# A change to a kernel

A Trainium2 kernel in Tile. Each change is traced through the code before it is run; then its result is given, and at the end why.

## The inputs

From the reference program:

~~~python
D_MODEL = 1024
BATCH = 1
SEQ = 512
DEPTH = 1
HEAD_DIM = 64
ROPE_THETA = 10000.0
NORM_EPS = 1e-6
NEG_INF = -1e30
DIFF_HEADS = 4
DIFF_V_DIM = 2 * HEAD_DIM
DIFF_WIDTH = DIFF_HEADS * DIFF_V_DIM
Q_BLOCK = 128
NSA_HEADS = 8
NSA_KV_GROUPS = 2
NSA_HEADS_PER_GROUP = NSA_HEADS // NSA_KV_GROUPS
NSA_WIDTH = NSA_HEADS * HEAD_DIM
KV_COLS = NSA_KV_GROUPS * HEAD_DIM
CMP_BLOCK = 32
CMP_STRIDE = 16
CMP_HIDDEN = 4 * HEAD_DIM
SLC_BLOCK = 64
SLC_TOPK = 16
WINDOW = 512
NSA_Q_BLOCK = 64
N_BRANCHES = 3
MIX_WIDTH = DIFF_WIDTH + NSA_WIDTH
IN_COLS = 2 * DIFF_HEADS * 2 * HEAD_DIM + DIFF_WIDTH + NSA_WIDTH + 6 * KV_COLS + NSA_HEADS * N_BRANCHES
D_FF = ((8 * D_MODEL + 3 * 256 - 1) // (3 * 256)) * 256
DEPTH_2 = 2
N_EVEN = (DEPTH_2 + 1) // 2
N_ODD = DEPTH_2 // 2
D_CONV_A = D_MODEL // 2
N_FOX_HEADS = (D_MODEL // 2) // HEAD_DIM
D_FOX = N_FOX_HEADS * HEAD_DIM
SHORT_CONV_WIDTH = 3
CONFORMER_CONV_WIDTH = 31
BLOCK_Q = 128
_FF_RAW = -(-8 * D_MODEL // 3)
OFF_GB = 0
def setup_inputs(seed=0):
    out = dict(first_inputs(seed))
    for name, value in second_inputs(seed + 1).items():
        if name != "x":
            out[name + "_2"] = value
    return out
def setup_inputs(seed=0):
    import zlib
    import numpy as np
    out = dict(_drawn_inputs(seed))
    spreads = {}
    factors = {'lambda_q2': 8.0,
     'k_cmp_pos': 8.0,
     'b_pw1_2': 5.798,
     'b_dw_2': 3.237,
     'ln_b_2': 6.635,
     'b_pw2_2': 3.814}
    for name, (base, spread) in spreads.items():
        noise = np.random.default_rng([zlib.crc32(name.encode()), seed]).standard_normal(out[name].shape)
        drawn = base * np.exp(spread * noise) if base else spread * noise
        out[name] = jnp.asarray(drawn.astype(out[name].dtype))
    for name, factor in factors.items():
        out[name] = (out[name] * factor).astype(out[name].dtype)
    return out
~~~

## The kernel

This version passes the check below. Parts that the changes do not touch are left out, as marked.

~~~python
from contextlib import ExitStack
from itertools import chain
import numpy as np
import concourse.bass as bass
import concourse.tile as tile
from concourse import mybir
from concourse._compat import with_exitstack
F32 = mybir.dt.float32
F32R = mybir.dt.float32r
BF16 = mybir.dt.bfloat16
AF = mybir.ActivationFunctionType
ALU = mybir.AluOpType
AX = mybir.AxisListType.X
MUL, ADD, SUB = ALU.mult, ALU.add, ALU.subtract
P = 128
S = 512
D = 1024
KC = D // P
DFF = 2816
NH = DFF // P
THIRDS = ((0, 8), (8, 8), (16, 6))
EPS = 1e-6
LN_EPS = 1e-5
NEG = -1e30
NC = 31
TAPS = 31
DQ, DK, DV, NQ, CK, CV, SK, SV, WK, WV, GT = (
# ... lines 28 to 45 left out
UNITS = _unit_list()
COLS = {}
def _col(name, n):
    COLS[name] = (sum(w for _, w in COLS.values()), n)
for _n in ("attn_pre", "attn_post", "ffn_pre", "ffn_post", "mix_pre0", "mix_post0", "ffn_pre0",
           "ffn_post0", "mix_pre1", "mix_post1", "ffn_pre1", "ffn_post1", "b_dw", "ln_g", "ln_b", "b_pw2"):
    _col(_n, 8)
_col("b_pw1", 16)
_col("w_dw", 8 * TAPS)
_col("w_short", 12)
_col("subln", 1)
_col("b_f", 8)
_col("lam", 256)
_col("pos", 32)
NCOLS = sum(w for _, w in COLS.values())
CONST = {}
for _n, _w in (("causal", 128), ("tri", 128), ("bm", 4), ("rowok", 16), ("cmpmask", 512),
               ("cos", 512), ("sin", 512)):
    CONST[_n] = (sum(w for _, w in CONST.values()), _w)
NCONST = sum(w for _, w in CONST.values())
NPT1 = 1
L1_WANT = (0.5,) * 9 + (0.75,) * 6 + (0, 0) + (1.05,)
L2_WANT = (2.3,)
NPE = (7,) * 5 + (16, 16, 12)
NPOOL = (10,) * 5 + (8, 8, 8)
NSUM = 6
NLATE = 5
CB = 9
NDIAG = max(NPE)
@with_exitstack
def kernel_body(ctx: ExitStack, tc: tile.TileContext, xT, cols_d, const_d, cw2_d, wts, outT):
    nc = tc.nc
    from concourse.masks import make_identity
    ctx.enter_context(tc.manual_schedule(engines={mybir.EngineType.PE}))
    constp = ctx.enter_context(tc.tile_pool(name="const", bufs=1))
    blkp = ctx.enter_context(tc.tile_pool(name="blk", bufs=12))
    rawp = ctx.enter_context(tc.tile_pool(name="raw", bufs=3))
    whp = ctx.enter_context(tc.tile_pool(name="wh", bufs=3))
    tmpp = ctx.enter_context(tc.tile_pool(name="tmp", bufs=7))
    smp = ctx.enter_context(tc.tile_pool(name="sm", bufs=8))
    statp = ctx.enter_context(tc.tile_pool(name="stat", bufs=2))
    accp = ctx.enter_context(tc.tile_pool(name="accp", bufs=1))
    dramp = ctx.enter_context(tc.tile_pool(name="dram", bufs=1, space=bass.MemoryType.DRAM))
    psum = ctx.enter_context(tc.tile_pool(name="psb", bufs=5, space=bass.MemoryType.PSUM))
    psum_s = ctx.enter_context(tc.tile_pool(name="pss", bufs=3, space=bass.MemoryType.PSUM))
    def blk(dt=F32):
        return blkp.tile([P, 4, S], dt, name="B", tag="B")
    def tmp(dt=F32):
        return tmpp.tile([P, S], dt, name="t", tag="t")
    def small(n=16):
        return smp.tile([P, n], F32, name="sm", tag="sm%d" % n)
    def bank(tag="b"):
        return psum.tile([P, S], F32, name=tag, tag="b")
    def sbank():
        return psum_s.tile([P, S], F32, name="s", tag="s")
    FULL = slice(0, S)
    HALF = (slice(0, S // 2), slice(S // 2, S))
    cols = constp.tile([P, NCOLS], F32, name="cols")
    gain0 = constp.tile([P, 8], F32, name="gain0")
    nc.sync.dma_start(out=gain0, in_=cols_d[:, 0:8])
    ident = constp.tile([P, P], F32, name="ident")
    make_identity(nc, ident)
    identb = constp.tile([P, P], BF16, name="identb")
    nc.gpsimd.tensor_copy(identb, ident)
    ones = constp.tile([P, P], F32, name="ones")
    nc.gpsimd.memset(ones, 1.0)
    mhalf = constp.tile([P, 4], F32, name="mhalf")
    nc.gpsimd.memset(mhalf, -0.5)
    maskn = constp.tile([P, P], BF16, name="maskn")
    maskp = constp.tile([P, P], BF16, name="maskp")
    tri = constp.tile([P, P], F32, name="tri")
    def col(name, i=0, n=1):
        o = COLS[name][0] + i
        return cols[:, o:o + n]
    wpools = [whp]
    wcount = [0]
    def wload(key, n=1024, lo=None, pool=None):
        raw = rawp.tile([P, 1024], F32, name="raw", tag="raw")
        nc.sync.dma_start(out=raw[:, :n], in_=wts[UNITS[key], :, :n])
        if pool is None:
            pool = wpools[wcount[0] % len(wpools)]
            wcount[0] += 1
        hi = pool.tile([P, 1024], F32R, name="whi", tag="whi")
        lw = pool.tile([P, 1024], F32R, name="wlo", tag="wlo")
        nc.scalar.activation(hi[:, :n], raw[:, :n], AF.Copy)
        (lo or nc.vector).tensor_tensor(lw[:, :n], raw[:, :n], hi[:, :n].bitcast(F32), op=SUB)
        return hi, lw
    def mm3(out, terms, start=True, stop=True):
        n = len(terms)
        for k, (ah, al, bh, bl) in enumerate(terms):
            nc.tensor.matmul(out, al, bh, start=start and k == 0, stop=False)
            nc.tensor.matmul(out, ah, bl, start=False, stop=False)
            nc.tensor.matmul(out, ah, bh, start=False, stop=stop and k == n - 1)
    class Act:
        def __init__(self, nch=8):
            self.h = [blk(F32R) for _ in range((nch + 3) // 4)]
            self.l = [blk(F32R) for _ in range((nch + 3) // 4)]
        def hi(self, c, ts=FULL):
            return self.h[c // 4][:, c % 4, ts]
        def lo(self, c, ts=FULL):
            return self.l[c // 4][:, c % 4, ts]
        def put(self, c, src, scale=None, ts=FULL):
            hi, lo = self.hi(c, ts), self.lo(c, ts)
            if scale is None:
                nc.scalar.activation(hi, src, AF.Copy)
                nc.vector.tensor_tensor(lo, src, hi.bitcast(F32), op=SUB)
            else:
                nc.scalar.activation(hi, src, AF.Copy, scale=scale)
                nc.vector.scalar_tensor_tensor(lo, src, scale, hi.bitcast(F32), op0=MUL, op1=SUB)
    def unit_mm(ps, w, act, k0, nk, woff=0, start=True, stop=True, ts=FULL):
        hi, lo = w
        mm3(ps, [(hi[:, woff + j * P:woff + (j + 1) * P], lo[:, woff + j * P:woff + (j + 1) * P],
                  act.hi(k0 + j, ts), act.lo(k0 + j, ts)) for j in range(nk)], start, stop)
    def unit_gen(ps, w, act, nk=KC, k0=0, woff=0, step=1, ts=FULL):
        for j in range(0, nk, step):
            n = min(step, nk - j)
            unit_mm(ps, w, act, k0 + j, n, woff + j * P, j == 0, j + n == nk, ts)
            yield 0.65 * n * (ts.stop - ts.start) / S
    def token_gen(ps, act, i, wv, step, n):
        for k in range(0, KC, 2):
            token_mm(ps, act, i, wv, step, n, (k, k + 1))
            yield 0.65 * n / 256
    def run(gen):
        for _ in gen:
            pass
    class Weave:
        def __init__(self, fill):
            self.fill = fill
            self.credit = 0.0
            self.over = False
        def want(self, t):
            self.credit += t
            while self.credit > 0 and not self.over:
                c = next(self.fill, None)
                if c is None:
                    self.over = True
                else:
                    self.credit -= c
        def until(self, cond):
            while not cond() and not self.over:
                c = next(self.fill, None)
                if c is None:
                    self.over = True
                else:
                    self.credit -= c
    class Start:
        def __init__(self, keys, pools):
            self.w = [wload(k, pool=p) for k, p in zip(keys, pools)]
            self.ps = None
        def step(self, act, k, ts):
            if self.ps is None:
                self.ps = [bank("mm") if n < 3 else sbank() for n in range(len(self.w))]
            for w, ps in zip(self.w, self.ps):
                o = slice(k * P, (k + 1) * P)
                mm3(ps[:, ts], [(w[0][:, o], w[1][:, o], act.hi(k, ts), act.lo(k, ts))], k == 0, k == KC - 1)
    class Stat:
        def __init__(self):
            self.acc = accp.tile([P, S], F32, name="acc", tag="acc")
            self.n = {}
            self.extra = [[], []]
        def add(self, src, ts=FULL, last=False):
            key = ts.start, ts.stop
            if last:
                t = tmp()
                nc.scalar.activation(t[:, ts], src, AF.Square)
                for h in range(2):
                    if ts == FULL or ts == HALF[h]:
                        self.extra[h].append(t)
            elif not self.n.get("any") and not self.n.get(key):
                nc.scalar.activation(self.acc[:, ts], src, AF.Square)
            else:
                t = tmp()
                nc.scalar.activation(t[:, ts], src, AF.Square)
# ... lines 219 to 222 left out
    def colsum(srcs, tiles=range(4)):
        ps = sbank()
        for i in tiles:
            for k, s in enumerate(srcs):
                nc.tensor.matmul(ps[:, i:i + 1], s[:, i * P:(i + 1) * P], ones[:, 0:1],
                                 start=k == 0, stop=k == len(srcs) - 1)
        return ps
    def bcast(src, tiles=range(4)):
        ps = sbank()
        for i in tiles:
            nc.tensor.transpose(ps[:, i * P:(i + 1) * P], src[:, i:i + 1].to_broadcast([P, P]), ident)
        return ps
    class Rstd:
        def __init__(self, stat):
            self.stat = stat
            self.rc = statp.tile([P, 4], F32, name="rc", tag="rc")
            self.R = statp.tile([P, S], F32, name="R", tag="R")
        def one(self, h):
            t = slice(2 * h, 2 * h + 2)
            ps = colsum([self.stat.acc] + self.stat.extra[h], range(2 * h, 2 * h + 2))
            ms = small(4)
            nc.vector.tensor_scalar(ms[:, t], ps[:, t], 1.0 / D, EPS, op0=MUL, op1=ADD)
            nc.gpsimd.tensor_tensor(self.rc[:, t], ms[:, t], mhalf[:, t], op=ALU.pow)
        def two(self, h):
            pr = bcast(self.rc, range(2 * h, 2 * h + 2))
            nc.scalar.activation(self.R[:, HALF[h]], pr[:, HALF[h]], AF.Copy)
        def within(self, gen, n1, n2):
            n = 0
            for _ in gen:
                n += 1
                if n == n1:
                    self.one(0)
                    self.one(1)
                if n == n2:
                    self.two(0)
                    self.two(1)
# ... lines 259 to 263 left out
        def post(c, h):
            ts = HALF[h]
            x = xs[c // 4][:, c % 4, ts]
            t = tmp()
            nc.vector.scalar_tensor_tensor(t[:, ts], f[c // 4][:, c % 4, ts], col(gpost, c), rs.R[:, ts],
                                           op0=MUL, op1=MUL)
            (nc.gpsimd if c % 2 else nc.vector).tensor_tensor(x, x, t[:, ts], op=ADD)
            if gpre:
                act.put(c, x, scale=col(gpre, c), ts=ts)
                st.add(x, ts)
            else:
                nc.sync.dma_start(out=outT[c * P:(c + 1) * P, ts], in_=x)
        def go(c, h):
            if gpre:
                start.step(act, c, HALF[h])
# ... lines 279 to 303 left out
    def out_first(key, kh, act, f, lo=None):
        for mp in range(4):
            w = wload((key, kh, mp), lo=lo)
            for mi in range(2):
                m = mp * 2 + mi
                ps = bank("mm")
                yield from unit_gen(ps, w, act, 4, 0, mi * 512)
                nc.scalar.activation(f[m // 4][:, m % 4, :], ps, AF.Copy)
    def out_second(key, kh, act, f, xs, gpost, gpre, start_keys, start_pools):
        fst = Stat()
        tail = []
        for mp in range(4):
            w = wload((key, kh, mp), pool=whp)
            for mi in range(2):
                m = mp * 2 + mi
                def unit(ts, m=m, mi=mi, w=w):
                    ps = bank("mm")
                    fm = f[m // 4][:, m % 4, ts]
                    yield from unit_gen(ps[:, ts], w, act, 4, 0, mi * 512, ts=ts)
                    nc.vector.tensor_tensor(fm, ps[:, ts], fm, op=ADD)
                    fst.add(fm, ts, last=m == 7)
                if mp < 2:
                    run(unit(FULL))
                else:
                    tail.append(lambda h, unit=unit: unit(HALF[h]))
        return transition(tail, fst, f, xs, gpost, gpre, start_keys, start_pools)
    dscr = dramp.tile([8, 2, P, NDIAG * P], F32, name="dscr")
    def diag_jobs(pool):
        wsp = pool.tile([P, 2, 8 * TAPS], F32R, name="wsp")
# ... lines 333 to 346 left out
    def ffn(l, xs, start, act, st, gpost, gpre, start_keys, start_pools, extra=None):
        rs = Rstd(st)
        R = rs.R
        f = [blk() for _ in range(2)]
        fst = None
        tail = []
        jobs = diag_jobs(extra) if extra else iter(())
        def pair(j):
            res = []
            for n in ("fg", "fu"):
                w = wload((n, l, j))
                ps = bank("mm")
                yield from unit_gen(ps, w, act, step=2)
                res.append(ps)
            pairs[j] = res
        pairs = {j: start.ps[2 * j:2 * j + 2] for j in range(2)}
        rs.within(pair(2), 2, 4)
        for t, (j0, nj) in enumerate(THIRDS):
# ... lines 365 to 381 left out
            for m in range(KC):
                w = wload(("fd", l, t, m), nj * P, pool=whp if t == 2 and m >= 5 else None)
                def down(ts, m=m, w=w, hid=hid, nj=nj, t=t):
                    ps = bank("mm")
                    yield from unit_gen(ps[:, ts], w, hid, nj, ts=ts)
                    fm = f[m // 4][:, m % 4, ts]
                    if t == 0:
                        nc.scalar.activation(fm, ps[:, ts], AF.Copy)
                    else:
                        nc.vector.tensor_tensor(fm, ps[:, ts], fm, op=ADD)
                    if t == 2:
                        fst.add(fm, ts, last=m == 7)
                if t == 2 and m >= 5:
                    tail.append(lambda h, down=down: down(HALF[h]))
                else:
                    run(down(FULL))
        return transition(tail, fst, f, xs, gpost, gpre, start_keys, start_pools)
    class PT:
        def __init__(self, pool, i):
            self.h = pool.tile([P, 1408], F32R, name="pth%d" % i)
            self.l = pool.tile([P, 1408], F32R, name="ptl%d" % i)
            for t in (self.h, self.l):
                nc.gpsimd.memset(t[:, 0:P].bitcast(F32), 0.0)
        AV = ((0, 640, 512, 0), (1, 256, 384, 128), (2, 1152, 256, 256), (3, 0, 256, 256))
        def fill(self, p):
            def piece(parts, off):
                ps = bank("pt")
                for n, (i, kb) in enumerate(parts):
                    nc.tensor.transpose(ps[:, n * P:(n + 1) * P], p[i][:, kb * P:(kb + 1) * P], ident)
                n = len(parts) * P
                nc.scalar.activation(self.h[:, off:off + n], ps[:, :n], AF.Copy)
                nc.vector.tensor_tensor(self.l[:, off:off + n], ps[:, :n], self.h[:, off:off + n].bitcast(F32), op=SUB)
            piece([(i, 0) for i in range(4)], 640)
            piece([(3, 3), (1, 1), (2, 1), (3, 1)], P)
            piece([(2, 2), (3, 2)], 1152)
        def av(self, out, passes, start, stop):
            n = 0
            for kb, off, w, q0 in self.AV:
                for lhs, which in passes:
                    rhs = (self.h if which == "h" else self.l)[:, off:off + w]
                    nc.tensor.matmul(out[:, q0:], lhs(kb), rhs, start=start and n == 0,
                                     stop=stop and n == 4 * len(passes) - 1)
                    n += 1
    def scores(q, k1, k2, i, mask):
        n = (i + 1) * P
        w = max(256, n)
        ps = sbank()
        ql = q[:, i * P:(i + 1) * P]
        nc.tensor.matmul(ps[:, :w], ql, k1[:, :w], start=True, stop=False)
        nc.tensor.matmul(ps[:, :w], ql, k2[:, :w], start=False, stop=False)
        nc.tensor.matmul(ps[:, i * P:n], identb, mask, start=False, stop=True)
        return ps, n
    def rows(ppool):
        p = ppool.tile([P, 1280], F32, name="p", tag="p")
        return [p[:, o:o + n] for o, n in ((0, 128), (128, 256), (384, 384), (768, 512))]
    def softmax_rows(ppool, q, k1, k2):
        nm, sm = small(4), small(4)
        ps_ = rows(ppool)
        for i in range(4):
            s, n = scores(q, k1, k2, i, maskn)
            nc.vector.tensor_reduce(nm[:, i:i + 1], s[:, :n], axis=AX, op=ALU.max, negate=True)
            nc.scalar.activation(ps_[i], s[:, :n], AF.Exp, bias=nm[:, i:i + 1], accum_out=sm[:, i:i + 1])
        return ps_, sm
    def fold_halves(av, dst):
        t = tmp()
        nc.scalar.activation(t[0:64], av[64:128], AF.Copy)
        nc.vector.tensor_tensor(dst, av[0:64], t[0:64], op=ADD)
    def token_mm(ps, act, i, wv, step, n, ks=range(KC)):
        mm3(ps, [(act.hi(k)[:, i * P:(i + 1) * P], act.lo(k)[:, i * P:(i + 1) * P],
                  wv[k // step][0][:, (k % step) * n:(k % step) * n + n],
                  wv[k // step][1][:, (k % step) * n:(k % step) * n + n]) for k in ks],
            ks[0] == 0, ks[-1] == KC - 1)
    def pipeline(units, fil, want, hooks={}):
        prev, tail = None, iter(())
        for k, u in enumerate(units + [None]):
            w = want[min(k, len(want) - 1)]
            if k in hooks:
                hooks[k]()
            for i in range(4):
                if u:
                    u.score(i)
                adv(tail)
                fil(k).want(w)
                if prev and i == 0:
                    prev.turn()
            run(tail)
            if prev:
                tail = iter(prev.apply())
                adv(tail)
                fil(k).want(w)
            prev = u
        run_spaced(tail, fil(k), w)
    def run_spaced(gen, fil, w):
        for _ in gen:
            fil.want(w)
    def adv(gen, n=1):
        for _ in range(n):
            next(gen, None)
    with ExitStack() as es:
        l1 = es.enter_context(tc.tile_pool(name="l1", bufs=1))
        xs0 = [blk() for i in range(2)]
        cR = l1.tile([P, S], F32, name="cR")
        sR = l1.tile([P, S], F32, name="sR")
        con = blk().rearrange("p c t -> p (c t)")[:, 0:788]
        bm = l1.tile([P, 4], F32, name="bm")
        rowok = l1.tile([P, 16], F32, name="rowok")
        cmpb = l1.tile([P, S], BF16, name="cmpb")
        def xload(c):
            nc.sync.dma_start(out=xs0[c // 4][:, c % 4, :], in_=xT[c * P:(c + 1) * P, :])
# ... lines 491 to 516 left out
        def cst(name):
            o, n = CONST[name]
            return con[:, o:o + n]
# ... lines 520 to 525 left out
        def proj(key, lo=None):
            w = wload(key, lo=lo)
            ps = bank("mm")
            unit_mm(ps, w, act, 0, KC)
            return ps
        def rope_gen(name, q, lo=None):
            ws = [wload(("in1", name + n), lo=lo) for n in "AB"]
            ps = []
            for w in ws:
                ps.append(bank("mm"))
                yield from unit_gen(ps[-1], w, act)
            scr[name] = rope_pair(name, q, ps)
        scr = {}
        def rope_pair(name, q, AB):
            A, B = AB
# ... lines 541 to 546 left out
            nc.gpsimd.tensor_tensor(t3, t3, t4, op=ADD)
            sc = 0.125 if q else 1.0
            for t, h in ((t1, t2), (t3, t4)):
                nc.scalar.activation(h.bitcast(F32R), t, AF.Copy, scale=sc)
                nc.vector.scalar_tensor_tensor(t, t, sc, h, op0=MUL, op1=SUB)
            d = dramp.tile([4, P, S], F32, name="scr_" + name)
# ... lines 553 to 555 left out
        def load_rows(d, order):
            t = blk(F32R)
            for n, i in enumerate(order):
                nc.sync.dma_start(out=t[32 * n:32 * n + 32].bitcast(F32),
                                  in_=d[i].rearrange("(m r) t -> r m t", m=4))
            return t
        def load_q(d):
            return load_rows(d, (0, 1, 2, 3))
        def load_k(d):
            return load_rows(d, (0, 1, 2, 3)), load_rows(d, (2, 3, 0, 1))
        VC = [l1.tile([P, 4, P], F32R, name="vc%d" % g) for g in range(2)]
        PC = [[l1.tile([P, S], F32R, name="pc%d%d" % (g, i)) for i in range(2)] for g in range(2)]
        gates = l1.tile([P, 4, 24], F32, name="gates")
        nlam = l1.tile([P, 1], F32, name="nlam")
        sub8 = l1.tile([P, 1], F32, name="sub8")
        ptp = es.enter_context(tc.tile_pool(name="pt1", bufs=1))
        pp = es.enter_context(tc.tile_pool(name="p1", bufs=2))
        PTs = [PT(ptp, i) for i in range(NPT1)]
        npt = [0]
        def next_pt():
            npt[0] += 1
            return PTs[npt[0] % len(PTs)]
        KA, KB = load_k(rope_pair("ks", False, start.ps[0:2]))
        Q = [load_q(rope_pair("nq0", True, pq))]
        VV = blk(F32R)
# ... lines 581 to 592 left out
        nc.vector.tensor_scalar(z, z, 1.0, None, op0=ADD)
        nc.vector.reciprocal(gates, z)
        cpp = ExitStack()
        cp = cpp.enter_context(tc.tile_pool(name="cmp", bufs=1))
# ... lines 597 to 617 left out
        cw2 = cp.tile([P, 2, 2, 64], F32, name="cw2")
# ... lines 619 to 633 left out
        def compress(s):
# ... lines 635 to 642 left out
            for w4 in range(4):
                raw = rawp.tile([P, 1024], F32, name="raw", tag="raw")
# ... lines 645 to 654 left out
            nc.vector.tensor_scalar(e, e, 1.0, None, op0=ADD)
            nc.vector.reciprocal(e, e)
            nc.vector.tensor_tensor(hs, ph[0:62, 0:256], e, op=MUL)
            yield
# ... lines 659 to 661 left out
            hT = cp.tile([P, 2, 62], F32, name="hT%d" % s)
            nc.scalar.activation(hT, pt[:, 0:128].rearrange("p (k n) -> p k n", k=2)[:, :, 0:62], AF.Copy)
            yield
            if s == 0:
# ... lines 666 to 669 left out
                for g in range(2):
                    ka, kb = KCb[:, 2 * g, :], KCb[:, 2 * g + 1, :]
                    src = pc[0:64, g * NC:(g + 1) * NC].unsqueeze(1).to_broadcast([64, 4, NC])
                    for h0, n in ((0, 3), (3, 1)):
                        if n > 1:
                            va = [t[:, 0:480].rearrange("p (h c) -> p h c", c=160)[:, :, 0:NC] for t in (ka, kb)]
                        else:
                            va = [t[:, 480:480 + NC].unsqueeze(1) for t in (ka, kb)]
                        sr = src[:, 0:n]
# ... lines 679 to 683 left out
            else:
                for g in range(2):
                    rep = cp.tile([P, 2, P], F32, name="rep%d" % g)
# ... lines 687 to 693 left out
                    vt = cp.tile([P, P], F32R, name="vt%d" % g)
# ... lines 695 to 699 left out
        def cmp_softmax(g):
# ... lines 701 to 713 left out
            ptv = pt.rearrange("p (a n) -> p a n", n=32)
            mx, sm = small(16), small(16)
            e = tmp()
            ev = e.rearrange("p (a n) -> p a n", n=32)
            nc.vector.tensor_reduce(mx, ptv, axis=AX, op=ALU.max)
            nc.vector.tensor_tensor(ev, ptv, mx.unsqueeze(2).to_broadcast([P, 16, 32]), op=SUB)
            nc.scalar.activation(e, e, AF.Exp)
            nc.vector.tensor_reduce(sm, ev, axis=AX, op=ADD)
            fac = small(16)
            nc.vector.reciprocal(fac, sm)
            nc.vector.tensor_tensor(fac, fac, rowok, op=MUL)
            nc.vector.tensor_tensor(
                fac.rearrange("p (i h) -> p i h", i=4), fac.rearrange("p (i h) -> p i h", i=4),
                gates.rearrange("p i (h b) -> p i h b", b=3)[:, :, 4 * g:4 * g + 4, 0], op=MUL)
            nc.vector.tensor_tensor(ev, ev, fac.unsqueeze(2).to_broadcast([P, 16, 32]), op=MUL)
            yield
            pb = bank("mm")
# ... lines 731 to 736 left out
        def dv_gen(c):
            if not dvt:
                dvt.extend((blk(F32R), blkx.tile([P, 4, S], F32R, name="dvl")))
            wv = [wload(("dv", c, i), lo=gp) for i in range(2)]
            for i in range(4):
                ps = bank("mm")
                yield from token_gen(ps[:, 0:256], act, i, wv, 4, 256)
                dh = dvt[0][:, i, c * 256:(c + 1) * 256]
                nc.scalar.activation(dh, ps[:, 0:256], AF.Copy, scale=rc[:, i:i + 1])
                nc.vector.scalar_tensor_tensor(dvt[1][:, i, c * 256:(c + 1) * 256], ps[:, 0:256], rc[:, i:i + 1],
                                               dh.bitcast(F32), op0=MUL, op1=SUB)
        c0, c1 = compress(0), compress(1)
        fil = Weave(chain(rope_gen("dq0", True), rope_gen("dk0", False)))
        for c in (c0, c1):
            for _ in range(4):
                adv(c)
                fil.want(0.65)
        adv(c0)
        fil.want(2.6)
        adv(c1)
        adv(c0)
        fil.want(2.6)
        adv(c1)
        fil.want(2.6)
        Q.append(load_q(scr["nq1"]))
        sm0 = cmp_softmax(0)
        adv(sm0)
        sm1 = cmp_softmax(1)
        adv(sm1)
        fil.want(2.6)
        adv(sm0)
        adv(sm1)
        fil.want(5.2)
        adv(sm0)
        adv(sm1)
        cpp.close()
        blkx = es.enter_context(tc.tile_pool(name="blkx", bufs=1))
        fil.want(100)
        mixn = Act(4)
        mixd = Act(4)
        qk = {}
        nsa_o = {}
        class NsaUnit:
            def __init__(self, g, hh, src):
                self.g, self.hh, self.src = g, hh, src
            def score(self, i):
                g, hh, src = self.g, self.hh, self.src
                kx = src * 2 + g
                if i == 0:
                    self.nm, self.sm, self.p = small(4), small(4), rows(pp)
                s, n = scores(Q[g][:, hh, :], KA[:, kx, :], KB[:, kx, :], i, maskn)
                nm = self.nm[:, i:i + 1]
                nc.vector.tensor_reduce(nm, s[:, :n], axis=AX, op=ALU.max, negate=True)
                nc.scalar.activation(self.p[i], s[:, :n], AF.Exp, bias=nm, accum_out=self.sm[:, i:i + 1])
                if i == 3:
                    fac = small(4)
                    nc.vector.reciprocal(fac, self.sm)
                    nc.vector.tensor_tensor(fac, fac, gates[:, :, (4 * g + hh) * 3 + 1 + src], op=MUL)
                    for i in range(4):
                        nc.vector.tensor_scalar(self.p[i], self.p[i], fac[:, i:i + 1], None, op0=MUL)
            def turn(self):
                self.pt = next_pt()
                self.pt.fill(self.p)
            def apply(self):
                g, hh, src = self.g, self.hh, self.src
                if src == 0:
                    nsa_o["av"] = bank("av")
                av = nsa_o["av"]
                lv = lambda kb: VVv[:, kb, src * 2 + g, :]
                self.pt.av(av, [(lv, "h"), (lv, "l")], src == 0, False)
                if src == 1:
                    nc.tensor.matmul(av, VC[g][:, hh, :], PC[g][0], start=False, stop=False)
                    nc.tensor.matmul(av, VC[g][:, hh, :], PC[g][1], start=False, stop=True)
                    if hh % 2 == 0:
                        nsa_o["o"] = tmp()
                    o = nsa_o["o"]
                    r0 = 64 * (hh % 2)
                    fold_halves(av, o[r0:r0 + 64])
                    if hh % 2:
                        mixn.put((4 * g + hh) // 2, o)
                return ()
        def load_d(i):
            qk[i] = (load_q(scr["dq%d" % i]),) + load_k(scr["dk%d" % i])
        class DiffUnit:
            def __init__(self, hd):
                self.hd = hd
            def score(self, i):
                hd = self.hd
                if i == 0:
                    self.s0, self.s1, self.f1, self.nm = small(4), small(4), small(4), small(8)
                    self.p = rows(pp)
                QD, KDa, KDb = qk[hd // 2]
                n = (i + 1) * P
                p1 = tmp()[:, :n]
                for m, (p, sm) in enumerate(((self.p[i], self.s0), (p1, self.s1))):
                    mm = 2 * (hd % 2) + m
                    s, n = scores(QD[:, mm, :], KDa[:, mm, :], KDb[:, mm, :], i, maskn)
                    nm = self.nm[:, 4 * m + i:4 * m + i + 1]
                    nc.vector.tensor_reduce(nm, s[:, :n], axis=AX, op=ALU.max, negate=True)
                    nc.scalar.activation(p, s[:, :n], AF.Exp, bias=nm, accum_out=sm[:, i:i + 1])
                fi = self.f1[:, i:i + 1]
                nc.vector.reciprocal(fi, self.s1[:, i:i + 1])
                nc.vector.scalar_tensor_tensor(fi, fi, nlam, self.s0[:, i:i + 1], op0=MUL, op1=MUL)
                nc.vector.scalar_tensor_tensor(self.p[i], p1, fi, self.p[i], op0=MUL, op1=ADD)
                if i == 3:
                    self.f0 = small(4)
                    nc.vector.reciprocal(self.f0, self.s0)
            def turn(self):
                self.pt = next_pt()
                self.pt.fill(self.p)
            def apply(self):
                hd, f0 = self.hd, self.f0
                av = bank("av")
                lh = lambda kb: dvt[0][:, kb, hd * P:(hd + 1) * P]
                ll = lambda kb: dvt[1][:, kb, hd * P:(hd + 1) * P]
                self.pt.av(av, [(lh, "h"), (lh, "l"), (ll, "h")], True, True)
                sq = tmp()
# ... lines 854 to 862 left out
                nc.vector.tensor_tensor(w, w, f0, op=MUL)
                yield
                pr = bcast(w)
                rd = tmp()
                nc.scalar.activation(rd, pr, AF.Copy)
                o = tmp()
                nc.vector.scalar_tensor_tensor(o, av, sub8, rd, op0=MUL, op1=MUL)
                mixd.put(hd, o)
        def out_gen():
            f1.extend(blk() for _ in range(2))
            yield from out_first("wo1", 1, mixn, f1, lo=gp)
        units = [NsaUnit(g, hh, src) for g in range(2) for hh in range(4) for src in range(2)]
        units += [DiffUnit(hd) for hd in range(4)]
        fills = [Weave(chain(rope_gen("dq1", True, gp), rope_gen("dk1", False, gp))),
                 Weave(chain(dv_gen(0), dv_gen(1))), Weave(out_gen())]
        def load_first():
            fills[1].want(100)
            load_d(0)
        pipeline(units, lambda k: fills[0 if k < 9 else 1 if k < 16 else 2], L1_WANT,
                 {9: lambda: fills[0].want(100), 15: load_first, 17: lambda: load_d(1)})
        fil = fills[2]
        fil.want(100)
        f = f1
    wxp = ctx.enter_context(tc.tile_pool(name="wx", bufs=3))
    starts = (wxp, wxp, wxp, whp)
    wpools.append(wxp)
    def reload_x(src):
        xs = [blk() for _ in range(2)]
        for i in range(2):
            nc.sync.dma_start(out=xs[i], in_=src[i * 512:(i + 1) * 512, :].rearrange("(c p) t -> p c t", p=P))
        return xs
    def ffn_keys(l):
        return [(n, l, j) for j in range(2) for n in ("fg", "fu")]
    xs = reload_x(xT)
    start, act, st = out_second("wo1", 0, mixd, f, xs, "attn_post", "ffn_pre", ffn_keys(0), starts)
    with tc.tile_pool(name="wsp", bufs=1) as wsp:
        start, act, st = ffn(0, xs, start, act, st, "ffn_post", "mix_pre0",
                             [("in2", n, c) for c in range(2) for n in ("q", "k")], starts, wsp)
    with ExitStack() as es:
        xd = dramp.tile([D, S], F32, name="xd")
        for i in range(2):
            nc.sync.dma_start(out=xd[i * 512:(i + 1) * 512, :].rearrange("(c p) t -> p c t", p=P), in_=xs[i])
        l2 = es.enter_context(tc.tile_pool(name="l2", bufs=1))
        ptp = es.enter_context(tc.tile_pool(name="pt2", bufs=1))
        pp = es.enter_context(tc.tile_pool(name="p2", bufs=2))
        rs = Rstd(st)
        rc, R = rs.rc, rs.R
        def proj2(key, lo=None):
            w = wload(key, lo=lo)
            ps = bank("mm")
            yield from unit_gen(ps, w, act)
            return ps
        fl = l2.tile([P, 4, 8], F32, name="fl")
        def v_gen(wv, n, step):
            V = blk(F32R)
# ... lines 918 to 930 left out
        def split2(c, ps, sc, dsts):
            t = tmp()
            nc.vector.tensor_tensor(t, ps, R, op=MUL)
            H, L = tmp(F32R), tmp(F32R)
            nc.scalar.activation(H, t, AF.Copy, scale=sc)
            nc.vector.scalar_tensor_tensor(L, t, sc, H.bitcast(F32), op0=MUL, op1=SUB)
            for a in range(2):
                r = slice(64 * a, 64 * a + 64)
                for dst, (u, v) in zip(dsts, ((H, L), (L, H))):
                    nc.sync.dma_start(out=dst[0:64, 2 * (c % 2) + a, :].bitcast(F32), in_=u[r].bitcast(F32))
                    nc.sync.dma_start(out=dst[64:128, 2 * (c % 2) + a, :].bitcast(F32), in_=v[r].bitcast(F32))
        QF, KF = [blk(F32R)], [(blk(F32R), blk(F32R))]
        vg = v_gen([wload(("vf", i), n, pool=whp) for i, n in enumerate((792, 792, 528))], 264, 3)
        def pieces():
            for k, t in enumerate(vg):
                yield t
                if k == 7:
                    for c in range(2):
                        split2(c, start.ps[2 * c], -0.125, QF)
                        split2(c, start.ps[2 * c + 1], 1.0, KF[0])
# ... lines 951 to 958 left out
        lf = l2.tile([P, 32], F32, name="lf")
# ... lines 960 to 964 left out
        def qk_more(c):
            if c == 2:
                QF.append(blk(F32R))
                KF.append((blk(F32R), blk(F32R)))
            ps = yield from proj2(("in2", "q", c), gp)
            split2(c, ps, -0.125, [QF[1]])
            ps = yield from proj2(("in2", "k", c), gp)
            split2(c, ps, 1.0, KF[1])
        mixa = []
        def conv_chunk(c):
            up = l2.tile([P, S + 2], F32, name="up")
# ... lines 976 to 982 left out
            y = tmp()
            ws = lambda k: col("w_short", c * 3 + k)
            nc.vector.tensor_scalar(y, up[:, 0:S], ws(0), None, op0=MUL)
            nc.vector.scalar_tensor_tensor(y, up[:, 1:S + 1], ws(1), y, op0=MUL, op1=ADD)
# ... lines 987 to 994 left out
        def filler2():
            for c in (2, 3):
                yield from qk_more(c)
            wv = [wload(("v2", i), pool=whp, lo=gp) for i in range(2)]
            yield from v_gen(wv, 256, 4)
            for c in range(4):
                yield from conv_chunk(c)
        class FoxUnit:
            def __init__(self, h):
                self.h = h
            def score(self, i):
                h = self.h
                if i == 0:
                    self.nm, self.sm, self.p = small(4), small(4), rows(pp)
                    self.ck = bank("ck")
                    for j in range(4):
                        nc.tensor.transpose(self.ck[:, j * P:(j + 1) * P],
                                            cc[:, j, h:h + 1].to_broadcast([P, P]), ident)
                q, ka, kb = QF[h // 4][:, h % 4, :], KF[h // 4][0][:, h % 4, :], KF[h // 4][1][:, h % 4, :]
                s, n = scores(q, ka, kb, i, maskp)
                p, nm = self.p[i], self.nm[:, i:i + 1]
                nc.scalar.activation(p, self.ck[:, :n], AF.Identity, bias=ncc[:, i, h:h + 1])
                nc.vector.tensor_tensor_reduce(p, s[:, :n], p, 1.0, 3.0e38, op0=ADD, op1=ALU.min, accum_out=nm)
                nc.scalar.activation(p, p, AF.Exp, scale=-1.0, bias=nm, accum_out=self.sm[:, i:i + 1])
                if i == 3:
                    fac = small(4)
                    nc.vector.reciprocal(fac, self.sm)
                    for i in range(4):
                        nc.vector.tensor_scalar(self.p[i], self.p[i], fac[:, i:i + 1], None, op0=MUL)
            def turn(self):
                self.pt = PTs[0]
                self.pt.fill(self.p)
            def apply(self):
                h = self.h
                av = bank("av")
                lv = lambda kb: Vf[h // 4][:, kb, h % 4, :]
                self.pt.av(av, [(lv, "h"), (lv, "l")], True, True)
                if h % 2 == 0:
                    fox_o["o"] = tmp()
                o = fox_o["o"]
                r0 = 64 * (h % 2)
                fold_halves(av, o[r0:r0 + 64])
                if h % 2:
# ... lines 1038 to 1040 left out
        fil = Weave(filler2())
        fil.want(7.8)
        pc = bank("mm")
        for i in range(4):
            for j in range(i + 1):
                nc.tensor.matmul(pc[:, 8 * i:8 * i + 8], tri if j == i else ones, lf[:, 8 * j:8 * j + 8],
                                 start=j == 0, stop=j == i)
        cc = l2.tile([P, 4, 8], F32, name="cc")
        ncc = l2.tile([P, 4, 8], F32, name="ncc")
        nc.vector.tensor_copy(cc, pc[:, 0:32].rearrange("p (i h) -> p i h", i=4))
        nc.vector.tensor_scalar(ncc, pc[:, 0:32].rearrange("p (i h) -> p i h", i=4), -1.0, None, op0=MUL)
        fil.want(2.6)
        pipeline([FoxUnit(h) for h in range(8)], lambda u: fil, L2_WANT, {4: lambda: fil.until(lambda: len(Vf) == 2)})
        fil.want(1000)
        mixa = mixa[0]
        f = [blk() for _ in range(2)]
# ... lines 1057 to 1061 left out
    with ExitStack() as es:
        l3 = es.enter_context(tc.tile_pool(name="l3", bufs=1))
        gtp = es.enter_context(tc.tile_pool(name="gt", bufs=3))
        ytp = es.enter_context(tc.tile_pool(name="yt", bufs=3))
        sqp = es.enter_context(tc.tile_pool(name="sq", bufs=2))
        rs = Rstd(st)
        R = rs.R
        cv = [blk() for _ in range(2)]
        PAD = TAPS - 1
        mu = l3.tile([P, S], F32, name="mu")
        rstd = l3.tile([P, S], F32, name="rstd")
        nshift = l3.tile([P, S], F32R, name="nshift")
        identr = l3.tile([P, P], F32R, name="identr")
        nc.scalar.activation(identr, ident, AF.Copy)
        s1 = l3.tile([P, S], F32, name="s1")
# ... lines 1077 to 1079 left out
        def pair(c):
            res = []
            for n in ("p1a", "p1g"):
                w = ws.pop((n, c), None) or wload((n, c))
                ps = bank("mm")
                yield from unit_gen(ps, w, act, step=2)
                res.append(ps)
            pairs[c] = res
        gated = {}
        def gate(c):
# ... lines 1090 to 1094 left out
            zg, ta = [gtp.tile([P, S], F32, name="g", tag="g") for _ in range(2)]
# ... lines 1096 to 1104 left out
        def diag_load(c):
            res = []
            for q in range(0, NPE[c], 8):
                n = min(8, NPE[c] - q)
                pool = wpools[wcount[0] % len(wpools)] if c < 5 else whp
                wcount[0] += 1
                d2 = [pool.tile([P, 1024], F32R, name="d" + t, tag=t) for t in ("whi", "wlo")]
                for i in range(2):
                    nc.sync.dma_start(out=d2[i][:, :n * P].bitcast(F32), in_=dscr[c, i, :, q * P:(q + n) * P])
                res += [(k, d2[0][:, (k - q) * P:(k - q + 1) * P], d2[1][:, (k - q) * P:(k - q + 1) * P])
                        for k in range(q, q + n)]
            return res
        def pe_taps(c, pcv, diag, uh, ul, ts=FULL, part=slice(None)):
            last = diag[part][-1][0] == NPE[c] - 1
            t0, t1 = ts.start, ts.stop
            mm3(pcv[:, ts], [(dh, dl, uh[:, k + t0:k + t1], ul[:, k + t0:k + t1]) for k, dh, dl in diag[part]],
                diag[part][0][0] == 0, last and c < 2)
            if last and c >= 2:
                nc.tensor.matmul(pcv[:, ts], identr, nshift[:, ts], start=False, stop=True)
        def long_conv(c, pcv, up, ts=FULL):
            tap = lambda k: col("w_dw", c * TAPS + k)
            x = lambda k: up[:, k + ts.start:k + ts.stop]
            k1 = NPE[c]
            k0 = k1 + NPOOL[c]
            y2 = ytp.tile([P, S], F32, name="y", tag="y")[:, ts]
# ... lines 1130 to 1138 left out
            for n, k in enumerate(range(k0, TAPS)):
                o = y if n % 2 else z
                if n == 0 or n == 1 and late:
                    nc.vector.tensor_scalar(o, x(k), tap(k), None, op0=MUL)
                else:
                    nc.vector.scalar_tensor_tensor(o, x(k), tap(k), pcv[:, ts] if n == 1 else o, op0=MUL, op1=ADD)
                yield
            nc.vector.tensor_tensor(y, y, z, op=ADD)
# ... lines 1147 to 1151 left out
        def sums(c, d):
# ... lines 1153 to 1156 left out
            t = sqp.tile([P, S], F32, name="q", tag="q")
            nc.scalar.activation(t, d, AF.Square)
            if c < NSUM:
                nc.gpsimd.tensor_tensor(s1, s1, d, op=ADD)
                nc.gpsimd.tensor_tensor(s2, s2, t, op=ADD)
                if c == NSUM - 1:
                    pend.append((s1, s2))
            else:
                pend.append((d, t))
        pend = []
# ... lines 1167 to 1221 left out
        q = sqp.tile([P, S], F32, name="q", tag="q")
        late.append((ds[c], q))
        m1, ms, rc = small(4), small(4), small(4)
        def square(h):
            nc.scalar.activation(q[:, HALF[h]], ds[KC - 1][:, HALF[h]], AF.Square)
# ... lines 1227 to 1248 left out
        nc.scalar.activation(ytp.tile([P, S], F32, name="y", tag="y")[:, 0:4], mhalf, AF.Silu)
# ... lines 1250 to 1259 left out
        def part(i):
            return ds[items[i][0]][:, items[i][1]]
        def centre(i):
            if i < n:
                nc.vector.tensor_tensor(part(i), part(i), mu[:, items[i][1]], op=SUB)
        def scale(i):
            if i < n:
                nc.vector.tensor_tensor(part(i), part(i), rstd[:, items[i][1]], op=MUL)
        def silu(i):
            if i < n:
                c = items[i][0]
                nc.scalar.activation(part(i), part(i), AF.Silu, scale=col("ln_g", c), bias=col("ln_b", c))
# ... lines 1272 to 1291 left out
            def pw2(ts, m=m, w=w):
                if m < 4:
                    ps = start.ps[m]
                else:
                    ps = bank("mm")
                    yield from unit_gen(ps[:, ts], w, vact, ts=ts)
                fm = f[m // 4][:, m % 4, ts]
                nc.scalar.activation(fm, ps[:, ts], AF.Identity, bias=col("b_pw2", m))
                fst.add(fm, ts, last=m == 7)
# ... lines 1301 to 1306 left out
def _chunk(W, k0, nk, cols):
    w = W[k0 * P:(k0 + nk) * P][:, cols]
    return w.reshape(nk, P, -1).transpose(1, 0, 2).reshape(P, -1)
def _pack_weights(a):
    out = np.zeros((len(UNITS), P, 1024), np.float32)
    def put(key, w):
        out[UNITS[key], :, :w.shape[1]] = w
    def halves(bases, which):
        return np.concatenate([np.arange(b + 32 * which, b + 32 * which + 32) for b in bases])
    W = a["w_in"][0]
# ... lines 1317 to 1354 left out
    W = a["w_in_2"][0]
# ... lines 1356 to 1363 left out
    W = a["w_pw1_2"][0]
# ... lines 1365 to 1371 left out
    def put(name, w):
        o, n = COLS[name]
        out[:, o:o + n] = w
# ... lines 1375 to 1392 left out
def _constants():
    out = np.zeros((P, NCONST), np.float32)
    def put(name, w):
        o, n = CONST[name]
        out[:, o:o + n] = w
# ... lines 1398 to 1408 left out
    put("cos", np.tile(np.cos(ang), (4, 1)))
    put("sin", np.tile(np.sin(ang), (4, 1)))
    return out
def kernel(**inputs):
# ... lines 1413 to 1424 left out
    args = [nc.dram_tensor(n, v.shape, mybir.dt.from_np(v.dtype), kind="ExternalInput").ap() for n, v in arrays.items()]
    out = nc.dram_tensor("out_0_dram", (D, S), F32, kind="ExternalOutput").ap()
# ... lines 1427 to 1431 left out
~~~

## The check

Each version is built for the chip and then run in the instruction-level simulator with its race detector on. The run must end, and the outputs must be finite and agree with the reference within bounds. A version can fail by a data race, a semaphore race, a deadlock, NaN or inf, wrong values, a read of memory that it has not written, or a refusal by the build. The simulator fills memory that was never written with NaN and refuses most reads of bytes that still belong to an earlier tile. Tile gives a tile its slot at its first write; tiles of one tag take their slots in the order in which the code first writes them, while other ready work may be reordered; a deadlock over slots is found when the kernel is built.

## Change 1, to the kernel above

~~~diff
--- before.py
+++ after.py
@@ -64,8 +64,9 @@
     CONST[_n] = (sum(w for _, w in CONST.values()), _w)
 NCONST = sum(w for _, w in CONST.values())
 NPT1 = 1
-L1_WANT = (0.5,) * 9 + (0.75,) * 6 + (0, 0) + (1.05,)
+L1_WANT = (0.52,) * 17 + (1.05,)
 L2_WANT = (2.3,)
+TURN = 1
 NPE = (7,) * 5 + (16, 16, 12)
 NPOOL = (10,) * 5 + (8, 8, 8)
 NSUM = 6
@@ -462,7 +463,7 @@
                     u.score(i)
                 adv(tail)
                 fil(k).want(w)
-                if prev and i == 0:
+                if prev and i == TURN:
                     prev.turn()
             run(tail)
             if prev:
@@ -788,11 +789,12 @@
                 nm = self.nm[:, i:i + 1]
                 nc.vector.tensor_reduce(nm, s[:, :n], axis=AX, op=ALU.max, negate=True)
                 nc.scalar.activation(self.p[i], s[:, :n], AF.Exp, bias=nm, accum_out=self.sm[:, i:i + 1])
-                if i == 3:
+                if i >= 2:
+                    r = slice(0, 3) if i == 2 else slice(3, 4)
                     fac = small(4)
-                    nc.vector.reciprocal(fac, self.sm)
-                    nc.vector.tensor_tensor(fac, fac, gates[:, :, (4 * g + hh) * 3 + 1 + src], op=MUL)
-                    for i in range(4):
+                    nc.vector.reciprocal(fac[:, r], self.sm[:, r])
+                    nc.vector.tensor_tensor(fac[:, r], fac[:, r], gates[:, r, (4 * g + hh) * 3 + 1 + src], op=MUL)
+                    for i in range(r.start, r.stop):
                         nc.vector.tensor_scalar(self.p[i], self.p[i], fac[:, i:i + 1], None, op0=MUL)
             def turn(self):
                 self.pt = next_pt()
@@ -1016,10 +1018,11 @@
                 nc.scalar.activation(p, self.ck[:, :n], AF.Identity, bias=ncc[:, i, h:h + 1])
                 nc.vector.tensor_tensor_reduce(p, s[:, :n], p, 1.0, 3.0e38, op0=ADD, op1=ALU.min, accum_out=nm)
                 nc.scalar.activation(p, p, AF.Exp, scale=-1.0, bias=nm, accum_out=self.sm[:, i:i + 1])
-                if i == 3:
+                if i >= 2:
+                    r = slice(0, 3) if i == 2 else slice(3, 4)
                     fac = small(4)
-                    nc.vector.reciprocal(fac, self.sm)
-                    for i in range(4):
+                    nc.vector.reciprocal(fac[:, r], self.sm[:, r])
+                    for i in range(r.start, r.stop):
                         nc.vector.tensor_scalar(self.p[i], self.p[i], fac[:, i:i + 1], None, op0=MUL)
             def turn(self):
                 self.pt = PTs[0]
~~~

### Trace

1. The diff, hunk by hunk.
 - Constants: `L1_WANT` goes from nine 0.5, six 0.75, two 0 and one 1.05 to seventeen 0.52 and one 1.05; `TURN = 1` is new. This alters how many filler steps are issued per unit.
 - `pipeline`: `prev.turn()` moves from `i == 0` to `i == TURN`. It touches tag "p" (2 slots), the PT tiles and PSUM tag "b" (5 slots).
 - `NsaUnit.score`: normalising is split into rows 0..2 at i=2 and row 3 at i=3. It touches `fac`, `self.sm`, `gates` and tag "sm4" (8 slots).
 - `FoxUnit.score`: the same split, without gates.

2. Does the later turn lose the `p` rows or the PT? In iteration k, `u.score(0)` writes unit k's `p` while unit k-1's `p` waits for `turn` at i=1, which makes two live tiles for two slots. Unit k+1's `p` is first written in iteration k+1, after `self.pt.fill(self.p)` of k-1 is in the code. The PT filled at i=1 of iteration k was last read by `apply` of unit k-2, at the end of iteration k-1. For Diff units those `av` matmuls are issued by the `adv(tail)` right after `tail = iter(prev.apply())`. In the last trip (`u` is None) the loop still reaches i=1, so the turn happens before `prev.apply()`. The order is kept.

3. Could tag "b" run out of its five banks? In the NSA phase the held banks are the `av` kept from src 0 to src 1 (one), rope_gen's A and B (two), and the pt pieces, each freed by its activation and subtraction. With two other banks free, pieces go through one or two at a time. In the Fox phase `ck` is held across score(0) to score(3), with one filler bank and the pt pieces beside it. Beside their own transposes, the pieces' consumers need only work that stands earlier in the code, such as the `av` matmuls that last read the PT, so every bank comes free.

4. Is `fac` read only where it is written? At i=2, r = slice(0,3): `nc.vector.reciprocal(fac[:, r], self.sm[:, r])` reads three sums, all written by the `accum_out` of i=0,1,2. `gates[:, r, (4 * g + hh) * 3 + 1 + src]` is [P,3], as is `fac[:, r]`. The loop uses columns 0..2. At i=3 a new `fac` has only column 3 written, and only column 3 is read. All operands are F32 in SBUF on the vector engine. The inner `for i` rebinds `i`, but nothing follows it in the function. The Fox hunk has the same columns. This split is sound.

5. Four small tiles per unit instead of three: nm, sm and two fac. The eight slots of sm4 cover two full units, and each fac ends with its multiplies in the same score. Diff units keep their number, with `f0` carried past the next iteration. No cycle arises.

6. Now the want values. `fills[0 if k < 9 else 1 if k < 16 else 2]`. For k=0..8 there are five wants per trip, 45 x 0.52 = 23.4 against 22.5 before. The two rope_gens cost 4 x 8 x 0.65 = 20.8, so fills[0] ends by the hook at 9 in any case. For k=9..14, 30 x 0.52 = 15.6, where the old 22.5 covered the 20.8 of two dv_gens (2 x 16 x 0.65). The remaining 5.2 are drained by `fills[1].want(100)` in `load_first` at 15, before `load_d(0)`. At k=15 the Weave is `over`, so its wants do nothing. That part is safe.

7. At k=16 the filler is fills[2], `Weave(out_gen())`, and w is now 0.52 where it was 0. With 0, `while self.credit > 0` was false, so nothing of out_gen was issued in iteration 16. What does out_gen read? `out_first("wo1", 1, mixn, f1, lo=gp)` runs `unit_gen(ps, w, act, 4, 0, mi * 512)`. With step 1, trip j issues three matmuls reading `act.hi(j)` and `act.lo(j)`, that is mixn chunk j, then yields 0.65.

8. Who writes the mixn chunks? `mixn.put((4 * g + hh) // 2, o)` is run in `NsaUnit.apply` for src 1 and odd hh. The units are ordered g, hh, src, so the unit index is 8g + 2hh + src. Chunk 0 comes from unit 3, chunk 1 from unit 7, chunk 2 from unit 11 and chunk 3 from unit 15. Unit n is applied after the i loop of iteration n+1. So chunks 0, 1 and 2 are written in iterations 4, 8 and 12, and chunk 3 only after the i loop of iteration 16.

9. Iteration 16 by hand, fills[2] starting with credit 0:
 - i=0: credit 0.52, j=0 issued (chunk 0), credit -0.13.
 - i=1: credit 0.39, j=1 issued (chunk 1), credit -0.26. Then `prev.turn()` of unit 15.
 - i=2: credit 0.26, j=2 issued (chunk 2), credit -0.39.
 - i=3: credit 0.13, above 0, so j=3 is issued: matmuls on `mixn.lo(3)` and `mixn.hi(3)`.
 Only after this come `run(tail)` and `tail = iter(prev.apply())`, which puts chunk 3. Is there an earlier writer of chunk 3 under these names? `mixn = Act(4)` allocates fresh blk tiles h[0] and l[0], and the only printed writer of mixn is that put. None writes chunk 3 earlier.

10. Could Tile repair this by ordering? Dependences follow the order of the code: the read comes first, so the later put becomes a write after a read and waits for the matmul. PE is also under `manual_schedule`, so its matmuls stay in code order. The read therefore meets bytes of the mixn slot that no write of this tile has covered. With tag "B" of 12 slots reused from earlier tiles, they are either an earlier tile's bytes or never written.

11. Neighbours of that finding: f1's first write is the evacuation after j=3. After the apply, credit is about -0.52 + 0.52 = 0, so that evacuation falls at or just after iteration 16's end, around the hook at 17; this adds no earlier fault. The `mm` bank held across unit 15's apply is one of five, beside `av`. No hang precedes the read.

12. Forecast: the turn move and the split normalisation hold. The want of 0.52 at k=16 starts out_gen one unit too soon, and its fourth step reads mixn chunk 3 before unit 15's apply writes it. This is certain on every schedule, since the code order itself is wrong. The first symptom should be a refused read of unwritten or stale bytes; NaN would be the second form of the same fault.

Verdict before the run: it reads memory that it has not written, or goes out of bounds (chance of passing: 3 in 100).

### Result

The version read memory that it had not written, or went out of bounds.

~~~text
RuntimeError: Attempt to read data for sbuf tensor B_1079 (id: 159) accessed memory that's potentially conflicting with
  - B_609 (line 93, id: 94)
~~~

## Trying a fix

Step 9 found it, with step 10 on stale bytes: `B_1079` (id 159) is likely mixn's high or low half, holding chunk 3; `B_609` (id 94, whose line 93 is given) is the slot's earlier tile. Entry 16 of `L1_WANT` must be zero again.

~~~diff
--- before.py
+++ after.py
@@ -65,5 +65,5 @@
 NCONST = sum(w for _, w in CONST.values())
 NPT1 = 1
-L1_WANT = (0.52,) * 17 + (1.05,)
+L1_WANT = (0.52,) * 16 + (0, 1.05)
 L2_WANT = (2.3,)
 TURN = 1
~~~

Entry 16 is 0, so `out_gen` issues nothing before iteration 17, after unit 15's apply has put chunk 3; the 1.05 keeps index 17. At k=15 `load_first` has already drained `fills[1]`, so 0.52 there does nothing. The later turn and the split normalisation stay. A remaining risk is a fault in left-out lines that only the simulator shows, from the shifted rope and value fillers or the Fox phase, which the first fault would have hidden; the trace above makes it unlikely. Chance of passing: 91 in 100.

The patched version passed the check.

The run confirms that a zero want in iteration 16 cures the fault; it was not run on a chip. "Entry 16 of `L1_WANT` must be zero again" claims too much: only out_gen's fourth step, the first that reads chunk 3, and the steps behind it have to come after unit 15's apply, so a small enough positive want there, or the selector `1 if k < 16 else 2`, is another place to mend. The patch gives up out_gen's overlap with iteration 16. The later turn and the split normalisation were run only together, not each alone.

## Why change 1 failed

The rule is code order: a generator's step may be issued only after the code has written every chunk that it reads, since dependences follow that order and no wait can supply a later write. Here chunk 3 is written late because `mixn.put((4 * g + hh) // 2, o)` stands in the apply that follows the i loop. Before the change a zero want protected the selector line.

The fault is also one on a chip: by the code's order the matmul multiplies an older tile's bytes (not run).

The trace in hindsight. Step 9 decided it, with step 8 naming the writer. One number is false, in step 6: "five wants per trip, 45 x 0.52 = 23.4 against 22.5". Trip 0 has no `prev`, so it has four wants, giving 44 x 0.52 = 22.88 against 22.0; both still exceed the 20.8 of the two rope_gens. The result settles the doubt of step 10 between an earlier tile's bytes and bytes never written: it was an earlier tile's. The turn move and the split normalisation stay in the patched version, which supports steps 2 to 5. No deciding step rested on left-out lines; the writers of `mixn` were all taken from printed lines.

To carry over. When a change lets a filler's steps be issued earlier, as a raised want does, run the generator's credit by hand for the iterations concerned, and check that every chunk each step reads has already been written in code order, above all where the writer's `apply` comes at the end of the same iteration.
